# A change to a kernel

A Trainium2 kernel in Tile. Each change is traced through the code before it is run; then its result is given, and at the end why.

## The inputs

From the reference program:

~~~python
D_MODEL = 1024
BATCH = 1
SEQ = 512
DEPTH = 2
GRID_W = 64
CTX_LEN = 256
HEAD_DIM = 64
MIX_WIDTH = D_MODEL
NA_WIDTH = MIX_WIDTH // 4
NA_HEADS = NA_WIDTH // HEAD_DIM
NA_WIN_ROWS = 8
NA_WIN_COLS = 16
SSD_WIDTH = MIX_WIDTH // 2
SSD_HEADDIM = 64
SSD_HEADS = SSD_WIDTH // SSD_HEADDIM
SSD_GROUPS = 2
SSD_HEADS_PER_GROUP = SSD_HEADS // SSD_GROUPS
SSD_STATE = 128
SSD_CONV = 5
SSD_CHUNK = 128
SSD_CONV_CH = SSD_WIDTH + 2 * SSD_GROUPS * SSD_STATE
GQA_WIDTH = MIX_WIDTH - NA_WIDTH - SSD_WIDTH
GQA_Q_HEADS = GQA_WIDTH // HEAD_DIM
GQA_KV_HEADS = GQA_Q_HEADS // 2
GQA_REP = GQA_Q_HEADS // GQA_KV_HEADS
Q_BLOCK = 128
ROPE_THETA = 10000.0
ROPE_PAIRS = HEAD_DIM // 4
NA_IN = 3 * NA_WIDTH
SSD_IN = SSD_WIDTH + SSD_CONV_CH + 2 * SSD_HEADS
GQA_IN = GQA_WIDTH + 2 * GQA_KV_HEADS * HEAD_DIM
IN_WIDTH = NA_IN + SSD_IN + GQA_IN
FFN_HIDDEN = -(-(8 * D_MODEL) // (3 * 256)) * 256
EPS = 1e-6
kernel_name = 'hybrid_na_ssd_gqa_dit_block'
def setup_inputs(seed: int = 0) -> dict:
    key = jax.random.key(seed)
    ks = jax.random.split(key, 26)
    f32 = jnp.float32
    L = DEPTH
    def nrm(k, shape, scale):
        return jax.random.normal(k, shape, f32) * scale
    dt0 = jnp.exp(jax.random.uniform(ks[12], (L, 2, SSD_HEADS), f32, math.log(1e-3), math.log(1e-1)))
    return {
        'x': nrm(ks[0], (BATCH, SEQ, D_MODEL), 1.0),
        'c': nrm(ks[1], (BATCH, D_MODEL), 1.0),
        'ctx': nrm(ks[2], (BATCH, CTX_LEN, D_MODEL), 1.0),
        'c_ctx': nrm(ks[3], (D_MODEL,), 1.0),
        'mod_w': nrm(ks[4], (L, D_MODEL, 6 * D_MODEL), 0.5 * D_MODEL ** -0.5),
        'mod_b': nrm(ks[5], (L, 6 * D_MODEL), 0.01),
        'norm_attn_w': 1.0 + nrm(ks[6], (L, D_MODEL), 0.05),
        'norm_ffn_w': 1.0 + nrm(ks[7], (L, D_MODEL), 0.05),
        'w_in': nrm(ks[8], (L, D_MODEL, IN_WIDTH), D_MODEL ** -0.5),
        'na_rpb': nrm(ks[9], (L, NA_HEADS, 2 * NA_WIN_ROWS - 1, 2 * NA_WIN_COLS - 1), 0.1),
        'ssd_conv_w': nrm(ks[10], (L, SSD_CONV, SSD_CONV_CH), SSD_CONV ** -0.5),
        'ssd_conv_b': nrm(ks[11], (L, SSD_CONV_CH), 0.01),
        'ssd_dt_bias': dt0 + jnp.log(-jnp.expm1(-dt0)),
        'ssd_a_log': jnp.log(jax.random.uniform(ks[13], (L, 2, SSD_HEADS), f32, 1.0, 16.0)),
        'ssd_d': 1.0 + nrm(ks[14], (L, SSD_HEADS), 0.05),
        'ssd_norm_w': 1.0 + nrm(ks[15], (L, SSD_WIDTH), 0.05),
        'q_norm_w': 1.0 + nrm(ks[16], (L, HEAD_DIM), 0.05),
        'k_norm_w': 1.0 + nrm(ks[17], (L, HEAD_DIM), 0.05),
        'w_out': nrm(ks[18], (L, MIX_WIDTH, D_MODEL), MIX_WIDTH ** -0.5),
        'ffn_w_gate': nrm(ks[19], (L, D_MODEL, FFN_HIDDEN), D_MODEL ** -0.5),
        'ffn_w_up': nrm(ks[20], (L, D_MODEL, FFN_HIDDEN), D_MODEL ** -0.5),
        'ffn_w_down': nrm(ks[21], (L, FFN_HIDDEN, D_MODEL), FFN_HIDDEN ** -0.5),
        'final_norm_w': 1.0 + nrm(ks[22], (D_MODEL,), 0.05),
    }
def setup_inputs(seed=0):
    import zlib
    import numpy as np
    out = dict(_drawn_inputs(seed))
    spreads = {}
    factors = {'mod_b': 3.386,
     'na_rpb': 35.344,
     'ssd_conv_b': 8.0,
     'ssd_d': 5.556,
     'ssd_norm_w': 3.674,
     'q_norm_w': 8.0,
     'k_norm_w': 8.0,
     'norm_ffn_w': 2.699}
    for name, (base, spread) in spreads.items():
        noise = np.random.default_rng([zlib.crc32(name.encode()), seed]).standard_normal(out[name].shape)
        drawn = base * np.exp(spread * noise) if base else spread * noise
        out[name] = __import__('jax').numpy.asarray(drawn.astype(out[name].dtype))
    for name, factor in factors.items():
        out[name] = (out[name] * factor).astype(out[name].dtype)
    return out
~~~

## The kernel

This version passes the check below. Parts that the changes do not touch are left out, as marked.

~~~python
import math
from contextlib import ExitStack
import concourse.bass as bass
import concourse.tile as tile
from concourse import mybir
from concourse._compat import with_exitstack
F32 = mybir.dt.float32
F32R = mybir.dt.float32r
AF = mybir.ActivationFunctionType
ALU = mybir.AluOpType
AX = mybir.AxisListType
P = 128
D = 1024
KB = 8
NX = 512
NC = 256
NT = NX + NC
NHID = 22
EPS = 1e-6
L = 2
@with_exitstack
def hybrid_kernel(ctx: ExitStack, tc: tile.TileContext, a, out, dbg=None):
    nc = tc.nc
    dbg = dbg or {}
    cst = ctx.enter_context(tc.tile_pool(name="cst", bufs=1))
    sb = ctx.enter_context(tc.tile_pool(name="sb", bufs=1))
    ps = ctx.enter_context(tc.tile_pool(name="ps", bufs=1, space=bass.MemoryType.PSUM))
    dr = ctx.enter_context(tc.tile_pool(name="dr", bufs=1, space=bass.MemoryType.DRAM))
    uid = [0]
    def nm(s):
        uid[0] += 1
        return f"{s}_{uid[0]}"
    def T(pool, tag, bufs, shape, dt=F32):
        return pool.tile(shape, dt, tag=tag, bufs=bufs, name=nm(tag))
    XT = ["KA", "KA", "KB", "KB", "QN", "QN", "PHA", "PHB"]
    HT = ["HY"] * 4 + ["HS"] * 4 + ["HZ"] * 4 + ["PHA"] * 2 + ["PHB"] * 2
    GT = ["GV"] * 2 + ["GX"] * 4 + ["GB"] * 2 + ["GT"] * 2 + ["GC"] * 2 + ["GK", "GR", "GR", "GR"]
    BUFS = {t: (XT + HT + GT).count(t) for t in XT + HT + GT}
    BUFS.update(XFB=2, YO=1, HD=1)
    def slot(tag, dt=F32, shape=(P, NT)):
        return T(sb, tag, BUFS[tag], list(shape), dt)
    def ma(shape=(P, 776), dt=F32):
        return T(sb, "MA", 2, list(shape), dt)
    def mb(shape=(P, 776), dt=F32):
        return T(sb, "MB", 2, list(shape), dt)
    def mc(shape, dt=F32):
        return T(sb, "MC", 1, list(shape), dt)
    def sa(shape=(P, 256), dt=F32):
        return T(sb, "SA", 2, list(shape), dt)
    def sb_(shape=(P, 256), dt=F32):
        return T(sb, "SB", 2, list(shape), dt)
    def tiny(n):
        if n <= 16:
            return T(sb, "tiny", 14, [P, n])
        return T(sb, "tiny36", 5, [P, n]) if n <= 36 else T(sb, "tiny96", 4, [P, n])
    turn = [0]
    def ps_s(i=None):
        if i is None:
            i = turn[0] = 1 - turn[0]
        return T(ps, f"S{i}", 1, [P, 1024])
    def ps_t():
        return T(ps, "PT", 2, [P, 512])
    def ps_sm():
        return T(ps, "sm", 2, [P, 512])
    class Split:
        def __init__(self):
            self.t = [ps_t(), None]
        def __getitem__(self, idx):
            c0, c1 = idx[1].start, idx[1].stop
            if c0 < 512:
                return self.t[0][:, c0:c1]
            if self.t[1] is None:
                self.t[1] = ps_sm()
            return self.t[1][:, c0 - 512 : c1 - 512]
    WB = {"wr": 2, "wh": 3, "wl": 3}
    V = nc.vector
    S = nc.scalar
    G = nc.gpsimd
    PE = nc.tensor
    POW = G
    c0 = cst.tile([P, 146], F32, name="c0", tag="c0")
    nc.sync.dma_start(c0, a["cpk0"])
    ident = c0[:, 0:P]
    cv = c0[:, P : P + 16]
    sel = c0[:, P + 16 : P + 18]
    ones = cst.tile([P, P], F32, name="ones", tag="ones")
    V.memset(ones, 1.0)
    mhalf = cst.tile([P, 64], F32, name="mhalf", tag="mhalf")
    V.memset(mhalf, -0.5)
    def load_consts():
        ncol = a["cpk1"].shape[1]
        c1 = cst.tile([P, ncol], F32, name="c1", tag="c1")
        nc.scalar.dma_start(c1, a["cpk1"])
        nrow = a["crow"].shape[1]
        c2 = cst.tile([P, nrow], F32, name="c2", tag="c2")
        nc.scalar.dma_start(c2, a["crow"].to_broadcast([P, nrow]))
        pos = [0, 0]
        def take(i, n):
            t = (c1, c2)[i][:, pos[i] : pos[i] + n]
            pos[i] += n
            return t
        r = {}
        for k in ("mod_b", "naw", "nfw", "convw", "convb", "ssdnw"):
            n = {"mod_b": 48, "naw": 8, "nfw": 8, "convw": 40, "convb": 8, "ssdnw": 4}[k]
            r[k] = [take(0, n) for _ in range(L)]
        r["masks"] = take(0, 4 * P)
        r["nam"] = take(0, 144)
        r["cosT"] = take(0, 256)
        r["sinT"] = take(0, 256)
        for k, n in (("dtb", 16), ("alog", 16), ("dsk", 8), ("qnw", 64), ("knw", 64)):
            r[k] = [take(1, n) for _ in range(L)]
        for l in range(L):
            V.tensor_scalar_mul(r["convw"][l], r["convw"][l], 0.5)
            V.tensor_scalar_mul(r["convb"][l], r["convb"][l], 0.5)
            V.tensor_scalar_mul(r["qnw"][l], r["qnw"][l], 0.125)
            S.activation(r["alog"][l], r["alog"][l], AF.Exp)
            V.tensor_scalar_mul(r["alog"][l], r["alog"][l], -1.0)
        return r
    cs = cst.tile([P, KB, 32], F32, name="cs", tag="cs")
    V.memset(cs, 0.0)
    sg0 = tiny(16)
    S.activation(sg0, cv, AF.Silu)
    V.tensor_copy(cs[:, :, 0:2], sg0.rearrange("p (k v) -> p k v", v=2))
    modT = [[None] * 12 for _ in range(L)]
    wtag = [0]
    def mod_loads(l, c, tags):
        w, k = [], 0
        for tag in tags:
            if tag in WB:
                wt, n = T(sb, tag, WB[tag], [P, 2, 512]), 2
            else:
                wt, n = T(sb, tag, BUFS[tag], [P, 1, 512]), 1
            src = a["mod_w"][l, k * P : (k + n) * P, c * 512 : (c + 1) * 512]
            nc.sync.dma_start(wt, src.rearrange("(k p) n -> p k n", p=P))
            w += [wt[:, i, :] for i in range(n)]
            k += n
        return w
    def mod_chunk(l, c, w=None):
        pm = ps_s()
        cc = T(sb, "cc", 1, [P, KB, 32])
        G.tensor_copy(out=cc, in_=cs)
        if w is None:
            w = mod_loads(l, c, [("wr", "wh", "wl")[(wtag[0] + i) % 3] for i in range(4)])
            wtag[0] += 4
        for k in range(KB):
            j = k % 4
            PE.matmul(
                pm[32 * j : 32 * j + 32, 0:512], lhsT=cc[:, k, :], rhs=w[k],
                start=(k < 4), stop=(k >= 4), tile_position=(0, 32 * j),
            )
        pt = pm[:, 512:520]
        for hf in range(2):
            ms = T(sb, "QF", 2, [P, 256])
            V.tensor_copy(ms, pm[:, hf * 256 : hf * 256 + 256])
            for s in range(2):
                o = 4 * hf + 2 * s
                PE.matmul(pt[:, o : o + 2], lhsT=ms[:, s * P : (s + 1) * P], rhs=sel, start=True, stop=True)
        m = cst.tile([P, 4, 2], F32, name=f"mod{l}_{c}", tag=f"mod{l}_{c}")
        V.tensor_tensor(
            m, pt.rearrange("p (s v) -> p s v", v=2),
            mod_b[l][:, 4 * c : 4 * c + 4].unsqueeze(2).to_broadcast([P, 4, 2]), ALU.add,
        )
        modT[l][c] = m
    def mod_ap(l, which, d, v):
        return modT[l][which * 2 + d // 4][:, d % 4, v : v + 1]
    def scale_tiles(l, which, nw):
        res = []
        for i in range(2):
            c = which * 2 + i
            t = cst.tile([P, 4, 2], F32, name=f"sc{l}_{c}", tag=f"sc{l}_{c}")
            V.scalar_tensor_tensor(
                t, modT[l][c], 1.0, nw[:, 4 * i : 4 * i + 4].unsqueeze(2).to_broadcast([P, 4, 2]),
                ALU.add, ALU.mult,
            )
            res.append(t)
        return res
    def rsqrt_small(ssq, n, inv):
        v = tiny(n)
        V.tensor_scalar(out=v, in0=ssq, scalar1=inv, scalar2=EPS, op0=ALU.mult, op1=ALU.add)
        return rsqrt(v, n)
    def rsqrt(v, n):
        y = tiny(n)
        POW.tensor_tensor(out=y, in0=v, in1=mhalf[:, 0:n], op=ALU.pow)
        t = tiny(n)
        V.scalar_tensor_tensor(t, y, -0.5, y, ALU.mult, ALU.mult)
        V.tensor_tensor(t, t, v, ALU.mult)
        r = tiny(n)
        V.scalar_tensor_tensor(r, t, 1.5, y, ALU.add, ALU.mult)
        return r
    def parts(ntok):
        return [(0, 0, NX)] + ([(1, NX, NT)] if ntok > NX else [])
    def split(hi, lo, src, scale=None):
        if scale is None:
            S.activation(hi, src, AF.Copy)
            V.tensor_tensor(lo, src, hi.bitcast(F32), ALU.subtract)
        else:
            S.activation(hi, src, AF.Copy, scale=scale)
            V.scalar_tensor_tensor(lo, src, scale, hi.bitcast(F32), ALU.mult, ALU.subtract)
    def h_tiles():
        return [slot(HT[d], F32R) for d in range(KB)], [slot(HT[8 + d], F32R) for d in range(KB)]
    def spread(rstd, n):
        pb = ps_sm()
        for tb in range(n // P):
            PE.matmul(
                pb[:, tb * P : (tb + 1) * P], lhsT=rstd[:, tb : tb + 1].to_broadcast([P, P]),
                rhs=ident, start=True, stop=True,
            )
        pbs = T(sb, "pr", 3, [P, NX])[:, 0:n]
        S.activation(pbs, pb[:, 0:n], AF.Copy)
        return pbs
    def make_h(l, xT, h, pbs, part, shi, sc):
        v, c0, c1 = part
        n = c1 - c0
        for d in range(KB):
            aside = d in (2, 4, 6)
            t1 = (mb if aside else ma)([P, NX])[:, 0:n]
# ... lines 217 to 226 left out
    def load_w(src, n):
        raw = T(sb, "wr", 2, [P, n])
        nc.sync.dma_start(raw, src)
        hi = T(sb, "wh", 3, [P, n], F32R)
        lo = T(sb, "wl", 3, [P, n], F32R)
        S.activation(hi, raw, AF.Copy)
        V.tensor_tensor(lo, raw, hi.bitcast(F32), ALU.subtract)
        return hi, lo
    def proj_ws(pt, wh, wl, xh, xl, nk, segs, ks=None):
        order = ks or list(range(nk))
        for k in order:
            w0 = wh[:, k * P : (k + 1) * P]
            w1 = wl[:, k * P : (k + 1) * P]
            for i, (w, xx) in enumerate(((w0, xh[k]), (w0, xl[k]), (w1, xh[k]))):
                for c0, c1 in segs:
                    PE.matmul(
                        pt[:, c0:c1], lhsT=w, rhs=xx[:, c0:c1],
                        start=(k == (0 if len(order) == 1 else order[0]) and i == 0),
                        stop=(k == (nk - 1 if len(order) == 1 else order[-1]) and i == 2),
                    )
    def proj_as(pt, ws, n, kper, xh, xl, t):
        for k in range(KB):
            wh, wl = ws[k // kper]
            o = (k % kper) * n
            h0, l0 = (z[k][:, t * P : (t + 1) * P] for z in (xh, xl))
            for i, (s, w) in enumerate(((h0, wh), (h0, wl), (l0, wh))):
                PE.matmul(
                    pt[:, 0:n], lhsT=s, rhs=w[:, o : o + n],
                    start=(k == 0 and i == 0), stop=(k == KB - 1 and i == 2),
                )
    def load_half(dst, src, r0, half, n):
        nc.sync.dma_start(dst[64 * half : 64 * half + 64, 0:n].bitcast(F32), src[r0 : r0 + 64, 0:n])
    def prep_q(src, r0, n):
        Q = slot("QN", F32R)
        for i in range(2):
            load_half(Q, src[i], r0, i, n)
        return Q
    def prep_k(src, r0):
        r = []
        for i in range(2):
            K = slot("KA" if i == 0 else "KB", F32R)
            for hf in range(2):
                load_half(K, src[i], r0, hf, NT)
            r.append(K)
        return r
    def attn(qk, V2, xk, kts, qcols, t2s, ydst, side=False):
        nkt = len(kts)
        nk = nkt * P
        nq = len(qcols) * P
        ng = (nkt + 2) // 3
        yt = sb_()
        for qi, q0 in enumerate(qcols):
            ph = [slot("PH" + "AB"[j], F32, (P, 6, P)) for j in range(2)]
            for j in range(2):
                Q, K1, K2 = qk[j]
                st = ps_s(1 if t2s is not None or side else j)
                o0 = 512 - (xk[1] - xk[0]) if xk else 512
                for i, K in enumerate((K1, K2)):
                    if xk:
                        PE.matmul(
                            st[:, o0:512], lhsT=Q[:, q0 : q0 + P], rhs=K[:, xk[0] : xk[1]],
                            start=(i == 0), stop=(i == 1),
                        )
                    PE.matmul(st[:, 512:768], lhsT=Q[:, q0 : q0 + P], rhs=K[:, 512:768], start=(i == 0), stop=(i == 1))
                m = tiny(8)
                if t2s is not None:
                    V.tensor_tensor_reduce(
                        out=st[:, o0:512], in0=st[:, o0:512], in1=t2s[j][qi], scale=1.0, scalar=-3.0e38,
                        op0=ALU.add, op1=ALU.max, accum_out=m[:, 0:1],
                    )
                    V.tensor_reduce(out=m[:, 1:2], in_=st[:, 512:768], op=ALU.max, axis=AX.X)
                    V.tensor_scalar(
                        out=m[:, 2:3], in0=m[:, 0:1], scalar1=m[:, 1:2], scalar2=-1.0, op0=ALU.max, op1=ALU.mult
                    )
                else:
                    V.tensor_reduce(out=m[:, 0:1], in_=st[:, o0:768], op=ALU.max, axis=AX.X)
                    V.tensor_scalar_mul(m[:, 2:3], m[:, 0:1], -1.0)
                pr = T(sb, "pr", 3, [P, nk])
                S.activation(pr, st[:, o0:768], AF.Exp, bias=m[:, 2:3], accum_out=m[:, 3:4])
                V.reciprocal(m[:, 4:5], m[:, 3:4])
                G.tensor_scalar(out=pr, in0=pr, scalar1=m[:, 4:5], scalar2=1.0, op0=ALU.mult, op1=ALU.mult)
                for i in range(ng):
                    n = min(3, nkt - 3 * i)
                    pt = ps_t()
                    for k in range(n):
                        kk = 3 * i + k
                        PE.transpose(pt[:, k * P : (k + 1) * P], pr[:, kk * P : (kk + 1) * P], ident)
                    ptv = pt[:, 0 : n * P].rearrange("p (k q) -> p k q", q=P)
                    dst = ph[j][:, 3 * i : 3 * i + n, :]
                    if i % 2 == 0:
                        S.activation(dst, ptv, AF.Copy)
                    else:
                        V.tensor_copy(dst, ptv)
            pv = ps_sm()
            for k in range(nkt):
                for j in range(2):
                    PE.matmul(
                        pv[64 * j : 64 * j + 64, 0:P], lhsT=V2(kts[k], j), rhs=ph[j][:, k, :],
                        start=(k == 0), stop=(k == nkt - 1), tile_position=(0, 64 * j),
                    )
            qs = slice(qi * P, (qi + 1) * P)
            if len(ydst.shape) == 3:
                yv = yt[:, 0:nq].rearrange("p (r c) -> p c r", r=8)[:, 16 * qi : 16 * qi + 16, :]
                S.activation(yv, pv[:, 0:P].rearrange("p (c r) -> p c r", r=8), AF.Copy)
            else:
                S.activation(yt[:, qs], pv[:, 0:P], AF.Copy)
        yv = yt[:, 0:nq]
        if len(ydst.shape) == 3:
            yv = yv.rearrange("p (r c) -> p r c", r=8)
        nc.sync.dma_start(ydst, yv)
    xT = [slot(t) for t in XT]
    ssq0 = tiny(12)
    def load_tok(tb):
        src = a["x"][tb * P : (tb + 1) * P, :] if tb < 4 else a["ctx"][(tb - 4) * P : (tb - 3) * P, :]
        for hf in range(2):
            pt = (ps_t if hf == 0 else ps_sm)()
            xin = (ma if hf == 0 else mb)([P, 512])
            nc.sync.dma_start(xin, src[:, hf * 512 : hf * 512 + 512])
            for i in range(4):
                PE.transpose(pt[:, i * P : (i + 1) * P], xin[:, i * P : (i + 1) * P], ident)
            S.activation(xin, xin, AF.Square, accum_out=ssq0[:, 6 * hf + tb : 6 * hf + tb + 1])
            for i in range(4):
                d = 4 * hf + i
                if d % 2 == 0:
                    S.activation(xT[d][:, tb * P : (tb + 1) * P], pt[:, i * P : (i + 1) * P], AF.Copy)
                else:
                    V.tensor_copy(xT[d][:, tb * P : (tb + 1) * P], pt[:, i * P : (i + 1) * P])
    for tb in range(4):
        load_tok(tb)
    mw = [mod_loads(0, 0, GT[0:8]), mod_loads(0, 2, GT[8:16])]
    C = load_consts()
    mod_b, naw, nfw = C["mod_b"], C["naw"], C["nfw"]
    convb, ssdnw = C["convb"], C["ssdnw"]
    convw = [t.rearrange("p (b j) -> p b j", j=5) for t in C["convw"]]
    dtb, alog, dsk, qnw, knw = (C[k] for k in ("dtb", "alog", "dsk", "qnw", "knw"))
    mU, mL, mSL, mSU = (C["masks"][:, i * P : (i + 1) * P] for i in range(4))
    nam = C["nam"].rearrange("p (i c) -> p i c", i=3)
    cosT = C["cosT"].rearrange("p (t c) -> p t c", t=4)
    sinT = C["sinT"].rearrange("p (t c) -> p t c", t=4)
    mod_chunk(0, 0, mw[0])
    mod_chunk(0, 2, mw[1])
    for tb in range(4, 6):
        load_tok(tb)
    mw = [mod_loads(0, 1, ["wh", "wl", "XFB", "XFB", "YO", "HD"]), mod_loads(0, 3, HT[4:8] + HT[12:16])]
    ssq1 = tiny(6)
    rstd = []
    for c0, c1 in ((0, 4), (4, 6)):
        V.tensor_tensor(ssq1[:, c0:c1], ssq0[:, c0:c1], ssq0[:, 6 + c0 : 6 + c1], ALU.add)
        rstd.append(spread(rsqrt_small(ssq1[:, c0:c1], c1 - c0, 1.0 / D), (c1 - c0) * P))
    mod_chunk(0, 1, mw[0])
    mod_chunk(0, 3, mw[1])
    def interleave(*gens):
        total = max(n for n, _ in gens)
        pos = [0] * len(gens)
        for i in range(total):
            for k, (n, g_) in enumerate(gens):
                while pos[k] < n and pos[k] * total <= i * n:
                    next(g_, None)
                    pos[k] += 1
        for n, g_ in gens:
            for _ in g_:
                pass
    for l in range(L):
        last = l == L - 1
        ntok = NX if last else NT
        xsegs = [(0, NX)]
        asegs = [(0, NX), (NX, NT)]
        osegs = xsegs if last else asegs
        ntt = ntok // P
        xcp = [(0, 0, NX), (1, NX, NT)]
        tparts = [(0, 0, 256), (0, 256, NX)] if last else xcp
        sc1 = scale_tiles(l, 1, naw[l])
        hh, hl = h_tiles()
        for r_, part in zip(rstd, xcp):
            make_h(l, xT, (hh, hl), r_, part, 0, sc1)
        xsp = []
        def wblk(i):
            return load_w(a["w_blk"][l, i].rearrange("p k c -> p (k c)"), 1024)
        def spill(pt, n, name, scale, perm):
            if perm:
                hi, lo = ma([P, NT], F32R), mb([P, NT], F32R)
            else:
                hi, lo = (T(sb, "pr", 3, [P, NT], F32R) for _ in range(2))
            if perm:
                pr_ = [(0, 512)] + ([(512, n)] if n > 512 else [])
            else:
                pr_ = [(0, n)]
            for c0, c1 in pr_:
                sv, hv, lv = pt[:, c0:c1], hi[:, c0:c1], lo[:, c0:c1]
                if perm and c0 == 0:
                    sv = sv.rearrange("p (r c) -> p c r", c=64)
                    hv, lv = (z.rearrange("p (c r) -> p c r", r=8) for z in (hv, lv))
                if scale == 1.0:
                    split(hv, lv, sv)
                else:
                    split(hv, lv, sv, scale)
            r = []
            for t in (hi, lo):
                d = dr.tile([P, NT], F32, name=nm(name), tag=nm(name))
                nc.sync.dma_start(d[:, 0:n], t[:, 0:n].bitcast(F32))
                r.append(d)
            return r
        ws = [wblk(i) for i in range(2)]
        pts = [ps_s(), Split()]
        for seg in osegs:
            for k in range(KB):
                for w, pt in zip(ws, pts):
                    proj_ws(pt, w[0], w[1], hh, hl, KB, [seg], [k])
        for d in range(KB):
            t = dr.tile([P, NT], F32, name=nm("xsp"), tag=f"xsp{l}_{d}")
            nc.sync.dma_start(t[:, 0:ntok], xT[d][:, 0:ntok])
            xsp.append(t)
        nqk = [spill(pts[i], ntok, "nq", 0.125, True) for i in range(2)]
        for i in range(2, 4):
            w = wblk(i)
            pt = ps_s()
            proj_ws(pt, w[0], w[1], hh, hl, KB, asegs)
            nqk.append(spill(pt, NT, "nk", 1.0, True))
        Vn = []
        for b in range(2):
            w = wblk(4 + b)
            pt = ps_s()
            proj_ws(pt, w[0], w[1], hh, hl, KB, asegs)
            t = mb([P, NT])
            S.activation(
                t[:, 0:512].rearrange("p (c r) -> p c r", r=8), pt[:, 0:512].rearrange("p (r c) -> p c r", c=64),
                AF.Copy,
            )
            S.activation(t[:, 512:768], pt[:, 512:768], AF.Copy)
            vt = slot("GV", F32, (P, 6, P))
            for i in range(2):
                pt = ps_t()
                for k in range(3):
                    PE.transpose(pt[:, k * P : (k + 1) * P], t[:, (3 * i + k) * P : (3 * i + k + 1) * P], ident)
                V.tensor_copy(vt[:, 3 * i : 3 * i + 3, :], pt[:, 0:384].rearrange("p (t c) -> p t c", c=P))
            Vn.append(vt)
        ydr = [dr.tile([P, NT], F32, name=nm("ydr"), tag=nm("ydr")) for _ in range(4)]
        nhalf = 2 if last else 3
        def na_bias(h, half):
            t2 = slot("GR", F32, (P, 2, 48, 8))
            rp = a["rpb"][l, h]
            for i in range(2):
                r0 = 32 - 16 * (half + i)
                nc.sync.dma_start(t2[:, i], rp[:, r0 : r0 + 48, :])
            G.tensor_tensor(
                out=t2, in0=t2, in1=nam[:, half : half + 2].unsqueeze(3).to_broadcast([P, 2, 48, 8]), op=ALU.add
            )
            return [t2[:, i].rearrange("p c r -> p (c r)") for i in range(2)]
        def na():
            for b in range(2):
                qk = []
                for j in range(2):
                    Q = prep_q(nqk[b], 64 * j, ntok)
                    qk.append((Q, *prep_k(nqk[2 + b], 64 * j)))
                def vsel(kt, j):
                    return Vn[b][:, kt, 64 * j : 64 * j + 64]
                for half in range(nhalf):
                    if half < 2:
                        yv = ydr[b][:, 0:512].rearrange("p (r c) -> p r c", c=64)
                        attn(
                            qk, vsel, (128 * half, 128 * half + 384), [half, half + 1, half + 2, 4, 5],
                            [256 * half, 256 * half + 128], [na_bias(2 * b + j, half) for j in range(2)],
                            yv[:, :, 32 * half : 32 * half + 32],
                        )
                    else:
                        attn(qk, vsel, None, [4, 5], [512, 640], None, ydr[b][:, 512:768], True)
                    yield
        Vg = slot("GK", F32, (P, 6, P))
        dtr = T(sb, "dtr", 1, [P, 6, 16])
        raws = [slot("GR", F32, (P, 6, P)) for _ in range(3)]
        ssr = tiny(36)
# ... lines 498 to 500 left out
        def head_in(pt, i, t):
            S.activation(raws[i][:, t, :], pt, AF.Copy)
            sq = sa([P, P])
            S.activation(sq, pt, AF.Square)
            o = 12 * i + 2 * t
            V.tensor_reduce(
                out=ssr[:, o : o + 2], in_=sq.rearrange("p (h c) -> p h c", c=64), op=ALU.add, axis=AX.X
            )
        def head_out(i, wvec, r, n):
# ... lines 510 to 513 left out
            for t in range(nt):
                w3 = wvec.unsqueeze(1).to_broadcast([P, 2, 64])
                rv = raw[:, t, :].rearrange("p (h c) -> p h c", c=64)
                G.tensor_tensor(out=rv, in0=rv, in1=w3, op=ALU.mult)
            c = T(sb, "pr", 3, [P, 4, P])
            s = T(sb, "pr", 3, [P, 4, P])
            for t in range(4):
                rv = raw[:, t, :]
# ... lines 522 to 544 left out
        def p_kv():
            wkv = []
            for i in range(3):
                k0, k1 = 3 * i, min(3 * i + 3, 8)
                wkv.append(load_w(a["w_kvdt"][l, :, k0:k1, :].rearrange("p k c -> p (k c)"), (k1 - k0) * 272))
            for t in range(6):
                pt = ps_sm() if t % 2 else ps_t()
                proj_as(pt, wkv, 272, 3, hh, hl, t)
                V.tensor_copy(Vg[:, t, :], pt[:, 128:256])
                V.tensor_tensor(dtr[:, t, :], pt[:, 256:272], dtb[l], ALU.add)
                head_in(pt[:, 0:P], 0, t)
        def p_q():
            wq = [load_w(a["w_q"][l, i].rearrange("p k c -> p (k c)"), 1024) for i in range(2)]
            for t in range(ntt):
                pt = ps_sm() if t % 2 else ps_t()
                proj_as(pt, wq, 256, 4, hh, hl, t)
                for i in range(2):
                    head_in(pt[:, i * P : (i + 1) * P], 1 + i, t)
# ... lines 563 to 566 left out
                def vsel(kt, j):
                    return Vg[:, kt, 64 * g : 64 * g + 64]
                for half in range(nhalf):
                    if half < 2:
                        attn(
                            qk, vsel, (0, 512), list(range(6)), [256 * half, 256 * half + 128], None,
                            ydr[2 + g][:, 256 * half : 256 * half + 256],
                        )
                    else:
                        attn(qk, vsel, None, [4, 5], [512, 640], None, ydr[2 + g][:, 512:768])
                    yield
        xs = [[slot("GX", F32, (P, 3, 256)) for _ in range(2)] for _ in range(2)]
        Bs, BT, CT = [None] * 2, [None] * 2, [None] * 2
        def p_xbc(b):
            conly = last and b >= 6
            w = wblk(6 + b)
            pt = ps_s(0 if b >= 3 else None)
            proj_ws(pt, w[0], w[1], hh, hl, KB, xsegs if conly else asegs)
            cp = ma()
            wid = 512 if conly else 770
            G.memset(cp[:, 0:2], 0.0)
            G.memset(cp[:, 514:516], 0.0)
            S.activation(cp[:, 2:514], pt[:, 0:512], AF.Copy)
            if not conly:
                G.memset(cp[:, 772:774], 0.0)
                S.activation(cp[:, 516:772], pt[:, 512:768], AF.Copy)
            ac = mb()
            S.activation(
                ac[:, 0:wid], cp[:, 0:wid], AF.Identity, scale=convw[l][:, b, 0:1], bias=convb[l][:, b : b + 1]
            )
            for j in range(1, 5):
                V.scalar_tensor_tensor(
                    ac[:, 0:wid], cp[:, j : j + wid], convw[l][:, b, j : j + 1], ac[:, 0:wid], ALU.mult, ALU.add
                )
            th = cp
            S.activation(th[:, 0:wid], ac[:, 0:wid], AF.Tanh)
            o = ac if b < 4 else slot("GT" if b < 6 else "GC")
            V.scalar_tensor_tensor(o[:, 0:512], th[:, 0:512], 1.0, ac[:, 0:512], ALU.add, ALU.mult)
            if not conly:
                V.scalar_tensor_tensor(o[:, 512:768], th[:, 514:770], 1.0, ac[:, 514:770], ALU.add, ALU.mult)
            if b < 6:
                if b >= 4:
                    Bs[b - 4] = slot("GB", F32, (P, 6, P))
                    BT[b - 4] = o
                for i in range(2):
                    pt = ps_t()
                    for k in range(3):
                        t = 3 * i + k
                        PE.transpose(pt[:, k * P : (k + 1) * P], o[:, t * P : (t + 1) * P], ident)
                    src = pt[:, 0:384].rearrange("p (t c) -> p t c", c=P)
                    if b < 4:
                        dst = xs[b // 2][i][:, :, (b % 2) * P : (b % 2) * P + P]
                    else:
                        dst = Bs[b - 4][:, 3 * i : 3 * i + 3, :]
                    S.activation(dst, src, AF.Copy)
            else:
                CT[b - 6] = o
        zsp = [dr.tile([P, 6, 256], F32, name=nm("zsp"), tag=nm("zsp")) for _ in range(2)]
        def p_z(g):
            wz = [load_w(a["w_z"][l, g, i].rearrange("p k c -> p (k c)"), 1024) for i in range(2)]
            for t in range(ntt):
                pt = ps_sm() if t % 2 else ps_t()
                proj_as(pt, wz, 256, 4, hh, hl, t)
                th = sa()
                S.activation(th, pt[:, 0:256], AF.Tanh, scale=0.5)
                V.scalar_tensor_tensor(th, th, 1.0, pt[:, 0:256], ALU.add, ALU.mult)
                nc.sync.dma_start(zsp[g][:, t, :], th)
        p_kv()
        p_q()
        r = rsqrt_small(ssr, 36, 1.0 / 64)
        for b in range(3):
            p_xbc(b)
            head_out(b, qnw[l] if b else knw[l], r, ntok if b else NT)
        def rest():
            for b in range(3, 8):
                p_xbc(b)
                yield
            for g in range(2):
                p_z(g)
                yield
        interleave((2 * nhalf, na()), (7, rest()))
        dtv = T(sb, "dtv", 1, [P, 6, 16])
        dA = T(sb, "dA", 1, [P, 6, 16])
        fl = lambda t: t.rearrange("p c h -> p (c h)")
        tmp = tiny(96)
        e1 = tiny(96)
        s1 = tiny(96)
        s2 = tiny(96)
        V.tensor_scalar_mul(tmp, fl(dtr), -1.0)
        V.tensor_tensor(tmp, fl(dtr), tmp, ALU.min)
        S.activation(e1, tmp, AF.Exp)
        V.tensor_scalar_add(tmp, e1, 2.0)
        V.reciprocal(s1, tmp)
        V.tensor_tensor(s1, s1, e1, ALU.mult)
        V.tensor_tensor(s2, s1, s1, ALU.mult)
        V.tensor_scalar(out=tmp, in0=s2, scalar1=2.0 / 17, scalar2=2.0 / 15, op0=ALU.mult, op1=ALU.add)
        for kk in (13, 11, 9, 7, 5, 3, 1):
            V.tensor_tensor(tmp, tmp, s2, ALU.mult)
            V.tensor_scalar_add(tmp, tmp, 2.0 / kk)
        V.tensor_tensor(tmp, tmp, s1, ALU.mult)
        V.scalar_tensor_tensor(fl(dtv), fl(dtr), 0.0, tmp, ALU.max, ALU.add)
        V.tensor_tensor(dA, dtv, alog[l].unsqueeze(1).to_broadcast([P, 6, 16]), ALU.mult)
        pd = ps_sm()
        for i, m in enumerate((mU, mL, mSL, mSU, ones)):
            PE.matmul(pd[:, i * 96 : (i + 1) * 96], lhsT=m, rhs=fl(dA), start=True, stop=True)
        EX = T(sb, "EX", 1, [P, 5, 6, 16])
        S.activation(EX.rearrange("p a c h -> p (a c h)"), pd[:, 0:480], AF.Exp)
        tdt = T(sb, "tdt", 1, [P, 6, 16])
        V.tensor_tensor(tdt[:, :, 0:8], dtv[:, :, 0:8], EX[:, 2, :, 0:8], ALU.mult)
        V.tensor_tensor(tdt[:, :, 8:16], dtv[:, :, 8:16], EX[:, 3, :, 8:16], ALU.mult)
        def hb(ap, w):
            return ap.unsqueeze(2).to_broadcast([P, ap.shape[1], w])
        ych = list(range(ntt))
        y = [[slot(t).rearrange("p (t c) -> p t c", c=256) for t in tt] for tt in (("HY", "HY"), ("HY", "HY"))]
        def ysl(g, c):
            return y[g][c // 3][:, c % 3, :]
        def xsl(g, c):
            return xs[g][c // 3][:, c % 3, :].rearrange("p (h q) -> p h q", q=64)
        def diag(c, g):
            h0 = 4 * g
            ua = ma([P, 4, P])
            la = mb([P, 4, P])
            G.tensor_tensor(
                out=ua, in0=mU.unsqueeze(1).to_broadcast([P, 4, P]), in1=hb(dA[:, c, h0 : h0 + 4], P), op=ALU.mult
            )
            V.tensor_tensor(la, mL.unsqueeze(1).to_broadcast([P, 4, P]), hb(dA[:, c, 8 + h0 : 12 + h0], P), ALU.mult)
            pd = ps_sm()
            PE.matmul(pd, lhsT=mSL, rhs=ua, start=True, stop=False)
            PE.matmul(pd, lhsT=mSU, rhs=la, start=False, stop=True)
            pg = pd[:, 0:P]
            cs_ = slice(c * P, (c + 1) * P)
            E = ua
# ... lines 699 to 706 left out
            V.tensor_tensor(E, E, gu.unsqueeze(1).to_broadcast([P, 4, P]), ALU.mult)
            xfb = T(sb, "XFB", 2, [P, 2, 4, 64])
            G.tensor_tensor(out=xfb[:, 0], in0=xsl(g, c), in1=hb(dtv[:, c, h0 : h0 + 4], 64), op=ALU.mult)
            V.tensor_tensor(xfb[:, 1], xsl(g, c), hb(dtv[:, c, 8 + h0 : 12 + h0], 64), ALU.mult)
            py = pd[:, 256:512]
            for h in range(4):
                o = py[:, h * 64 : h * 64 + 64]
                PE.matmul(o, lhsT=E[:, h, :], rhs=xfb[:, 0, h, :], start=True, stop=False)
                PE.matmul(o, lhsT=Wb[:, h, :], rhs=xfb[:, 1, h, :], start=False, stop=True)
            ydst = ysl(g, c)
            G.tensor_tensor(
                out=ydst.rearrange("p (h q) -> p h q", q=64), in0=xsl(g, c), in1=hb(dsk[l][:, h0 : h0 + 4], 64), op=ALU.mult
            )
            V.tensor_tensor(ydst, py, ydst, ALU.add)
        fo = [4, 5, 0, 1, 2, 3]
        bo = [5, 4, 3, 2, 1, 0]
        hst = [None]
        def step(i):
            hs = hst[0]
            nhs = [slot("HS")[:, 0:512] for _ in range(2)] if i < 5 else None
            for dd, order in enumerate((fo, bo)):
                c = order[i]
                if i > 0 and c in ych:
                    py = ps_t()
                    for g in range(2):
# ... lines 732 to 734 left out
                        )
                    yo = T(sb, "YO", 1, [P, 8, 64])
                    V.tensor_tensor(
                        yo, py.rearrange("p (h q) -> p h q", q=64), hb(EX[:, dd, c, 8 * dd : 8 * dd + 8], 64), ALU.mult
# ... lines 739 to 742 left out
                if i < 5:
# ... lines 744 to 757 left out
                    else:
                        hd = T(sb, "HD", 1, [P, 8, 64])
                        V.tensor_tensor(
                            hd, hs[dd].rearrange("p (h q) -> p h q", q=64),
# ... lines 762 to 767 left out
        def load_z():
            for g in range(2):
                for i in range((ntt + 2) // 3):
                    n = min(3, ntt - 3 * i)
                    t = slot("HZ").rearrange("p (t c) -> p t c", c=256)
                    nc.sync.dma_start(t[:, 0:n, :], zsp[g][:, 3 * i : 3 * i + n, :])
                    zt.append(t)
        YT = ["GX"] * 4 + ["GB"] * 2 + ["GT"] * 2 + ["GV"] * 2 + ["GC"] * 2 + ["GK", "GR", "GR", "GR"]
# ... lines 776 to 790 left out
        def y_out(b):
            pt = ps_s()
            for t in range(ntt):
                PE.transpose(pt[:, t * P : (t + 1) * P], ysl(b // 2, t)[:, (b % 2) * P : (b % 2) * P + P], ident)
            k = 2 + b
            yh[k], yl[k] = (slot(t, F32R) for t in YT[2 * b : 2 * b + 2])
            split(yh[k][:, 0:ntok], yl[k][:, 0:ntok], pt[:, 0:ntok], ssdnw[l][:, b : b + 1])
        def y_in(b):
            src = ma([P, NT]) if b % 2 else mb([P, NT])
            nc.sync.dma_start(src[:, 0:ntok], ydr[b][:, 0:ntok])
            k = b if b < 2 else b + 4
            yh[k], yl[k] = (slot(t, F32R) for t in YT[8 + 2 * b : 10 + 2 * b])
            split(yh[k][:, 0:ntok], yl[k][:, 0:ntok], src[:, 0:ntok])
        def ssd():
            load_z()
            if not last:
                for c in (4, 5):
                    for g in range(2):
                        diag(c, g)
                        yield
            for i in range(6):
                step(i)
                yield
                if i == 1 and not last:
                    gate(4, 5)
                    yield
# ... lines 817 to 825 left out
        def extra():
            todo = [(1, c) for c in range(4, 12)] if last else [(0, c) for c in range(4, 12)] + [(1, c) for c in range(4)]
            for z in todo:
                mod_chunk(*z)
                yield
# ... lines 831 to 835 left out
        xT = [slot(t) for t in XT]
        for d in range(KB):
            nc.sync.dma_start(xT[d][:, 0:ntok], xsp[d][:, 0:ntok])
        acc = None
        korder = [2, 3, 4, 5, 0, 1, 6, 7]
        def residual(d, pt, which, prts, sqacc):
            nonlocal acc
            for v, c0, c1 in prts:
                V.scalar_tensor_tensor(
                    xT[d][:, c0:c1], pt[:, c0:c1], mod_ap(l, which, d, v), xT[d][:, c0:c1], ALU.mult, ALU.add
                )
            if not sqacc:
                return None
            c0, c1 = prts[0][1], prts[-1][2]
# ... lines 850 to 854 left out
            S.activation(sq, xT[d][:, c0:c1], AF.Square)
            if 0 < d < KB - 1:
                V.tensor_tensor(acc[:, c0:c1], acc[:, c0:c1], sq, ALU.add)
            return sq
        def token_sums(src, n):
            pq = ps_sm()
            for tb in range(n):
                PE.matmul(
                    pq[:, tb : tb + 1], lhsT=src[:, tb * P : (tb + 1) * P], rhs=ones[:, 0:1], start=True, stop=True
                )
            return pq[:, 0:n]
        fin = False
        def tail_blocks(load, nk, xh, xl, which, order, then):
            d0, d1 = KB - 2, KB - 1
            ws = [load(d) for d in (d0, d1)]
            pts = [ps_s() for _ in ws]
# ... lines 871 to 888 left out
        def load_wo(d):
            return load_w(a["w_out"][l, d].rearrange("p k c -> p (k c)"), 1024)
        for d in range(KB - 2):
            w = load_wo(d)
            pt = ps_s()
            proj_ws(pt, w[0], w[1], yh, yl, KB, osegs, korder)
            residual(d, pt, 2, parts(ntok), True)
        sc2 = scale_tiles(l, 4, nfw[l])
        hs2 = []
        def norm2(part, r_):
            if not hs2:
                hs2.extend(h_tiles())
            make_h(l, xT, hs2, r_, part, 3, sc2)
        tail_blocks(load_wo, KB, yh, yl, 2, korder, norm2)
        hh, hl = hs2
        def load_gu(name, j):
            return load_w(a[name][l, j].rearrange("p k c -> p (k c)"), 1024)
        def final(part, r_):
            if part[1] == 0:
                for i in range(2):
                    fw.append(slot(HT[i])[:, 0:512])
                    nc.scalar.dma_start(fw[i], a["fnw"][:, i * 512 : i * 512 + 512].to_broadcast([P, 512]))
            for t in range(part[1] // P, part[2] // P):
                tt = t - part[1] // P
                for i in range(2):
# ... lines 914 to 917 left out
                    V.scalar_tensor_tensor(o, pt, r_[:, tt : tt + 1], fw[i], ALU.mult, ALU.mult)
                    nc.sync.dma_start(out[t * P : (t + 1) * P, i * 512 : i * 512 + 512], o)
        fw = []
        j0 = 0
        groups = [8, 7, 7]
        for gi, ng in enumerate(groups):
            gh, gl_ = [], []
            for j in range(j0, j0 + ng):
                if j == 0:
                    ws = [load_gu(n, 0) for n in ("w_gate", "w_up")]
                    pg, pu = ps_s(), Split()
                    for part in tparts:
                        for k in range(KB):
                            for w, pt in zip(ws, (pg, pu)):
                                proj_ws(pt, w[0], w[1], hh, hl, KB, [part[1:]], [k])
                else:
                    w = load_gu("w_gate", j)
                    pg = ps_s()
                    proj_ws(pg, w[0], w[1], hh, hl, KB, osegs)
                sg = ma([P, NT])
                S.activation(sg[:, 0:ntok], pg[:, 0:ntok], AF.Silu)
                if j > 0:
                    w = load_gu("w_up", j)
                    pu = ps_s()
                    proj_ws(pu, w[0], w[1], hh, hl, KB, osegs)
                gg = mb([P, NT])
                for c0, c1 in osegs if j == 0 else [(0, ntok)]:
# ... lines 945 to 951 left out
            def load_dn(d):
                return load_w(a["w_down"][l, d, :, j0 : j0 + ng, :].rearrange("p k c -> p (k c)"), ng * P)
            for d in range(KB - 2 if fin else KB):
                w = load_dn(d)
                pt = ps_s()
# ... lines 957 to 976 left out
    def act(w):
        n = w.shape[-1]
        return w.reshape(2, 2, 4, 128, n).transpose(0, 1, 3, 2, 4)
# ... lines 980 to 1024 left out
def kernel(**inputs):
# ... lines 1026 to 1030 left out
    for k, v in arrs.items():
        arrays[f"in_{k}_dram"] = v
        aps[k] = nc.dram_tensor(f"in_{k}_dram", v.shape, mybir.dt.from_np(v.dtype), kind="ExternalInput").ap()
    o = nc.dram_tensor("out_0_dram", (512, 1024), F32, kind="ExternalOutput").ap()
# ... lines 1035 to 1039 left out
~~~

## The check

Each version is built for the chip and then run in the instruction-level simulator with its race detector on. The run must end, and the outputs must be finite and agree with the reference within bounds. A version can fail by a data race, a semaphore race, a deadlock, NaN or inf, wrong values, a read of memory that it has not written, or a refusal by the build. The simulator fills memory that was never written with NaN and refuses most reads of bytes that still belong to an earlier tile. Tile gives a tile its slot at its first write; tiles of one tag take their slots in the order in which the code first writes them, while other ready work may be reordered; a deadlock over slots is found when the kernel is built. The race detector takes semaphore waits and drains, with what follows from them, as order. Queue order serves between TensorE's matmuls and transposes, except in the row-tile case below; on another engine it does not order a compute instruction's write after an earlier compute instruction's read, whatever the distance. It also counts as data races, when nothing orders them, two engines on one PSUM bank and 32-partition quadrant, reads included; two matmuls from different row tiles of one tiling mode into one bank and quadrant; and two Pool instructions in which different Q7 cores both read or both write the same 16 partitions, the cores being counted from each operand's start partition. A wait on an engine's compute instruction covers its earlier compute instructions. Most reads of SBUF or PSUM bytes last written under another tensor's name are refused, padding included.

## Change 1, to the kernel above

~~~diff
--- before.py
+++ after.py
@@ -33,7 +33,7 @@
     def T(pool, tag, bufs, shape, dt=F32):
         return pool.tile(shape, dt, tag=tag, bufs=bufs, name=nm(tag))
     XT = ["KA", "KA", "KB", "KB", "QN", "QN", "PHA", "PHB"]
-    HT = ["HY"] * 4 + ["HS"] * 4 + ["HZ"] * 4 + ["PHA"] * 2 + ["PHB"] * 2
+    HT = ["HY"] * 4 + ["HS"] * 4 + ["HZ"] * 4 + ["PHA", "PHB", "HC", "QN"]
     GT = ["GV"] * 2 + ["GX"] * 4 + ["GB"] * 2 + ["GT"] * 2 + ["GC"] * 2 + ["GK", "GR", "GR", "GR"]
     BUFS = {t: (XT + HT + GT).count(t) for t in XT + HT + GT}
     BUFS.update(XFB=2, YO=1, HD=1)
@@ -123,13 +123,15 @@
     V.tensor_copy(cs[:, :, 0:2], sg0.rearrange("p (k v) -> p k v", v=2))
     modT = [[None] * 12 for _ in range(L)]
     wtag = [0]
-    def mod_loads(l, c, tags):
+    def mod_loads(l, c, tags, after=None):
         w, k = [], 0
         for tag in tags:
             if tag in WB:
                 wt, n = T(sb, tag, WB[tag], [P, 2, 512]), 2
             else:
                 wt, n = T(sb, tag, BUFS[tag], [P, 1, 512]), 1
+            if after is not None:
+                G.tensor_copy(out=wt[:, :, 0:1], in_=after[:, 0:n, 0:1])
             src = a["mod_w"][l, k * P : (k + n) * P, c * 512 : (c + 1) * 512]
             nc.sync.dma_start(wt, src.rearrange("(k p) n -> p k n", p=P))
             w += [wt[:, i, :] for i in range(n)]
@@ -137,10 +139,10 @@
         return w
     def mod_chunk(l, c, w=None):
         pm = ps_s()
-        cc = T(sb, "cc", 1, [P, KB, 32])
+        cc = T(sb, "HC", 1, [P, KB, 32])
         G.tensor_copy(out=cc, in_=cs)
         if w is None:
-            w = mod_loads(l, c, [("wr", "wh", "wl")[(wtag[0] + i) % 3] for i in range(4)])
+            w = mod_loads(l, c, [("wr", "wh", "wl")[(wtag[0] + i) % 3] for i in range(4)], cc)
             wtag[0] += 4
         for k in range(KB):
             j = k % 4
@@ -333,7 +335,7 @@
         yv = yt[:, 0:nq]
         if len(ydst.shape) == 3:
             yv = yv.rearrange("p (r c) -> p r c", r=8)
-        nc.sync.dma_start(ydst, yv)
+        nc.scalar.dma_start(ydst, yv)
     xT = [slot(t) for t in XT]
     ssq0 = tiny(12)
     def load_tok(tb):
@@ -423,7 +425,7 @@
             r = []
             for t in (hi, lo):
                 d = dr.tile([P, NT], F32, name=nm(name), tag=nm(name))
-                nc.sync.dma_start(d[:, 0:n], t[:, 0:n].bitcast(F32))
+                nc.scalar.dma_start(d[:, 0:n], t[:, 0:n].bitcast(F32))
                 r.append(d)
             return r
         ws = [wblk(i) for i in range(2)]
@@ -630,7 +632,7 @@
                 th = sa()
                 S.activation(th, pt[:, 0:256], AF.Tanh, scale=0.5)
                 V.scalar_tensor_tensor(th, th, 1.0, pt[:, 0:256], ALU.add, ALU.mult)
-                nc.sync.dma_start(zsp[g][:, t, :], th)
+                nc.scalar.dma_start(zsp[g][:, t, :], th)
         p_kv()
         p_q()
         r = rsqrt_small(ssr, 36, 1.0 / 64)
~~~

### Trace

1. The diff, in order.
 - `HT`: entries 12 to 15 change from PHA, PHA, PHB, PHB to PHA, PHB, HC, QN. `BUFS` is counted from the lists, so pool tags PHA, PHB, QN and HC are touched.
 - `mod_loads`: a new parameter `after`, and a GpSimd copy into column 0 of each weight tile before its DMA.
 - `mod_chunk`: `cc` moves from tag "cc" to tag "HC", bufs 1, shape [P, 8, 32]; `cc` is passed as `after` when the weights are loaded inside.
 - `attn`, `spill`, `p_z`: the DMA stores to `ydst`, `d` and `zsp` move from `nc.sync` to `nc.scalar`.

2. Counts after the first hunk. XT holds KA 2, KB 2, QN 2, PHA 1, PHB 1. HT holds HY 4, HS 4, HZ 4, PHA 1, PHB 1, HC 1, QN 1. GT holds none of PHA, PHB, QN or HC. So PHA falls from 3 to 2, PHB from 3 to 2, QN rises from 2 to 3, and HC is 1. `BUFS.update(XFB=2, YO=1, HD=1)` does not alter HC. A full slot is 768 x 4 = 3072 bytes per partition. The change is -3072 -3072 +3072 +3072, and the old "cc" tag of 8 x 32 x 4 = 1024 bytes goes away, so the pool shrinks by 1024 bytes. Space closes.

3. New GpSimd copy. `G.tensor_copy(out=wt[:, :, 0:1], in_=after[:, 0:n, 0:1])`: the output is [P, 2, 1] for "wr", "wh", "wl" and the input is [P, 2, 1] of `cc`, fp32 in SBUF on both sides, legal for GpSimd. Who writes `cc` first? `G.tensor_copy(out=cc, in_=cs)` stands before the call, and `cs` is filled by the memset and the copy from `sg0`. Each Q7 core reads and writes its own 16 partitions in both copies. The DMA then overwrites the same bytes of `wt`, a write after write on one tile that Tile orders with a semaphore. This closes. In the prologue `after` is None, so no copy is added there.

4. Tag HC has users of two kinds that could hold it at once. The users are `cc` in every `mod_chunk`, the tile `hl[6]` from `h_tiles` (HT[14]), and any `mod_loads` call whose tag list names HT[14]. Is there such a call? `mw = [mod_loads(0, 1, ["wh", "wl", "XFB", "XFB", "YO", "HD"]), mod_loads(0, 3, HT[4:8] + HT[12:16])]`. HT[4:8] is HS four times and HT[12:16] is now PHA, PHB, HC, QN. None of these is in WB, so each gives one k block of [P, 1, 512], 2048 bytes. The list therefore fills k = 0..3 from HS, k = 4 from PHA, k = 5 from PHB, k = 6 from HC and k = 7 from QN.

5. First writes of tag HC in code order through the prologue, with one slot.
 - `mod_chunk(0, 0, mw[0])`: `cc` number 1 is written, read by eight matmuls with `lhsT=cc[:, k, :]`, then released.
 - `mod_chunk(0, 2, mw[1])`: `cc` number 2 takes the slot after that release, is read and released. The weights of these two chunks sit in GT[0:8] and GT[8:16], which contain no HC, so both close.
 - `mod_loads(0, 3, ...)`: the weight tile for k = 6 takes the HC slot by the DMA into `wt`. Its only reader is the k = 6 matmul of `mod_chunk(0, 3, mw[1])`, and it is released after that matmul.
 - `mod_chunk(0, 1, mw[0])`: `cc` number 3 is first written by `G.tensor_copy(out=cc, in_=cs)`. It needs the HC slot, held by the k = 6 weight tile.
 - `mod_chunk(0, 3, mw[1])`: `cc` number 4, again HC.

6. Can the weight tile be released before `cc` number 3 needs the slot? Its reader is `PE.matmul(pm[32 * j : 32 * j + 32, 0:512], lhsT=cc[:, k, :], rhs=w[k], ...)` at k = 6, j = 2, in chunk (0, 3). That instruction's `lhsT` is `cc` number 4 and its `rhs` is the weight tile. Number 4 comes after number 3 in the tag's order, and number 3 waits for the weight tile's release. So the release waits for the matmul, the matmul waits for number 4, number 4 waits for number 3, and number 3 waits for the release.

7. Would another order help? No. Even with number 3 placed before the weight DMA, the one matmul at k = 6 reads two distinct live tiles, `cc` number 4 and the weight tile, from a tag with one slot. Neither can be given up before that matmul has run. The cycle is independent of the schedule. In the version before, `cc` had its own tag and HT[12:16] gave PHA and PHB two weights each, within 3 slots beside one `xT` tile each, so the loop did not exist.

8. The other new holders in the same load. PHA: `xT[6]` holds one of 2 and the k = 4 weight takes the second. PHB likewise with `xT[7]`. QN: `xT[4]` and `xT[5]` hold two of 3 and the k = 7 weight takes the third. These are released after chunk (0, 3), so `h_tiles` could then take them; none adds a cycle of its own.

9. Later use of QN and PHA in `attn`: `hl[7]` holds one QN slot until `p_z`, leaving two for the two Q tiles of one `b`; `hl[4]` and `hl[5]` hold one slot of PHA and PHB each, leaving one each for `ph`. Before, two of three were held, so also one was left. The counts serve. In `extra`, the printed `todo` chunks write `cc` into HC after the last printed readers of `hl[6]` in `p_z`, and `norm2` takes HC for `hs2` later; the lines after `extra` that place it are left out.

10. Moved stores. `nc.scalar.dma_start` from `yv`, `t` and `th` in SBUF to DRAM tiles is a plain copy, fp32 on both sides after the bitcast, so ACT may issue it. The Trainium skill's DMA page says that sync and scalar DMAs run on the same 16 engines and that a dependent DMA must wait for the first one's completion semaphore; Tile puts that wait between each store and the later load of `nqk`, `ydr` or `zsp`, since these are its DRAM tiles. This closes.

11. Weighing. Only one fault is found, and it is met when slots are allocated, before any instruction is simulated: the k = 6 matmul of `mod_chunk(0, 3, mw[1])` needs `cc` and its weight tile at once in the single HC slot. It is certain on every order. The forecast is a deadlock over slots, found when the kernel is built.

Verdict before the run: it deadlocks (chance of passing: 2 in 100).

### Result

The version deadlocked.

~~~text
DeadlockException: Deadlock detected!
Tile HC_87_380 (needed by I-381, InstTensorCopy from kernel.py::143) is waiting for a slot of tag 'HC' of pool 'sb' (bufs=1); all of that tag's slots are held by HC_71_342.
Tile wr_175_788 (needed by I-789, InstDMACopy from kernel.py::231) is waiting for a slot of tag 'wr' of pool 'sb' (bufs=2); all of that tag's slots are held by wr_155_658, wr_165_723.
Tile wh_156_660 (needed by I-662, InstActivation from kernel.py::234) is waiting for a slot of tag 'wh' of pool 'sb' (bufs=3); all of that tag's slots are held by wh_127_513, wh_130_519, wh_59_318.
If the tiles on a line above must be live at the same time, raise bufs= for their tag or give some of them another tag.
  line 1037, in kernel: with tile.TileContext(nc, schedule_with_timeline_sim=True) as tc:
~~~

## Trying a fix

Steps 4 to 7 found this fault: HC_87_380, written at I-381, is `cc` of chunk (0, 1), and HC_71_342 is the k = 6 weight. The held wh_59_318 is chunk (0, 1)'s weight. That weight needs another tag; HZ has four slots free.

~~~diff
--- before.py
+++ after.py
@@ -370,5 +370,5 @@
     for tb in range(4, 6):
         load_tok(tb)
-    mw = [mod_loads(0, 1, ["wh", "wl", "XFB", "XFB", "YO", "HD"]), mod_loads(0, 3, HT[4:8] + HT[12:16])]
+    mw = [mod_loads(0, 1, ["wh", "wl", "XFB", "XFB", "YO", "HD"]), mod_loads(0, 3, HT[4:8] + HT[11:14] + HT[15:16])]
     ssq1 = tiny(6)
     rstd = []
~~~

The list becomes HS four times, HZ, PHA, PHB, QN: still eight blocks, none in HC. Both `cc` tiles can pass in turn. `hl[3]` of `h_tiles` later waits for the HZ slot until chunk (0, 3) has read its weight, but chunk (0, 3) needs no `h` tile, so this closes no cycle. No count or space total changes. The remaining risk is a second cycle over HC or QN near the left-out lines around `extra`, which the first deadlock would have hidden; it looks small. Chance of passing: 87 in 100.

The patched version passed the check.

The run confirms that the slot cycle is gone and no second fault shows under the check; it was not run on a chip. The weight that had to leave `HC` is the k = 6 block of chunk (0, 3), HC_71_342. It is not wh_59_318, which stays in `wh` and was held only because chunk (0, 1) waited for its `cc`. The patch cures the fault for the check: all eight weight blocks are still loaded ahead. It gives up no part of change 1, only an `HZ` slot until chunk (0, 3) has read it. Giving `cc` its own tag again would also break this cycle, but would take back that part of the change; it was not run.

## Why change 1 failed

The deciding rule is that a slot is given at first write and kept until the tile's last reader is done, so a one-slot tag cannot supply two different tiles as the operands of one matmul. The order of first writes and the search for such deadlocks at build come from the check's description. Before change 1, the separate tag "cc" kept `cc` out of every weight list.

On a chip. The build stops while the instructions are being ordered, so no program exists and nothing reaches a chip.

The trace in hindsight. The forecast was right. Steps 4 to 7 decided it, and they hold. Step 9 rested partly on left-out lines for where `extra` runs. The patched version keeps `HC` for every `cc` and keeps the moved `nc.scalar` stores of step 10, so its pass settles the doubt of step 9 and bears out step 10 under the check. No second fault was named.

To carry over. When a scratch tile is moved onto a shared tag with one slot, list every tag list that now yields that tag, including slices such as `HT[12:16]`. Then check whether any one instruction reads two of its tiles, and also whether the last reader of one tile depends on another tile whose first write comes later in the tag's order. Either is a deadlock when the tag has one slot.
